# A change to a kernel

A Trainium2 kernel in Tile. Each change is traced through the code before it is run; then its result is given, and at the end why.

## The inputs

From the reference program:

~~~python
D_MODEL = 1024
BATCH = 1
SEQ = 512
DEPTH = 2
GRID_W = 64
Q_BLOCK = 128
ROPE_THETA = 10000.0
EPS = 1e-6
GQA_HEADS = 8
GQA_KV_HEADS = 2
GQA_GROUP = GQA_HEADS // GQA_KV_HEADS
GQA_HEAD_DIM = 64
GQA_WIDTH = GQA_HEADS * GQA_HEAD_DIM
GQA_KV_WIDTH = GQA_KV_HEADS * GQA_HEAD_DIM
MLA_HEADS = 8
MLA_Q_RANK = 256
MLA_KV_RANK = 128
MLA_NOPE_DIM = 64
MLA_ROPE_DIM = 32
MLA_V_DIM = 64
MLA_QK_DIM = MLA_NOPE_DIM + MLA_ROPE_DIM
MLA_WIDTH = MLA_HEADS * MLA_V_DIM
MIX_WIDTH = GQA_WIDTH + MLA_WIDTH
IN_SIZES = (GQA_WIDTH, GQA_KV_WIDTH, GQA_KV_WIDTH, MLA_Q_RANK, MLA_KV_RANK + MLA_ROPE_DIM)
IN_WIDTH = sum(IN_SIZES)
IN_OFFSETS = tuple(int(v) for v in np.cumsum(IN_SIZES)[:-1])
MEM_TOKENS = 256
MEM_HEADS = 4
MEM_HEAD_DIM = 128
MEM_WIDTH = MEM_HEADS * MEM_HEAD_DIM
N_EXPERTS = 16
EXPERT_FF = 512
EC_CAPACITY_FACTOR = 2
kernel_name = "hybrid_gqa_mla_memxattn_ecmoe_encoder"
_drawn_inputs = setup_inputs
def setup_inputs(seed: int = 0) -> dict:
    key = jax.random.key(seed)
    ks = iter(jax.random.split(key, 32))
    L = DEPTH
    def w(shape, fan_in):
        return jax.random.normal(next(ks), shape, jnp.float32) * fan_in ** -0.5
    def gain(shape):
        return 1.0 + 0.02 * jax.random.normal(next(ks), shape, jnp.float32)
    return {
        "x": jax.random.normal(next(ks), (BATCH, SEQ, D_MODEL), jnp.float32),
        "mem": jax.random.normal(next(ks), (BATCH, MEM_TOKENS, D_MODEL), jnp.float32),
        "ln_mix": gain((L, D_MODEL)),
        "w_in": w((L, D_MODEL, IN_WIDTH), D_MODEL),
        "gqa_q_norm": gain((L, GQA_HEAD_DIM)),
        "gqa_k_norm": gain((L, GQA_HEAD_DIM)),
        "mla_q_norm": gain((L, MLA_Q_RANK)),
        "mla_kv_norm": gain((L, MLA_KV_RANK)),
        "w_q_b": w((L, MLA_Q_RANK, MLA_HEADS * MLA_QK_DIM), MLA_Q_RANK),
        "w_kv_b": w((L, MLA_KV_RANK, MLA_HEADS * (MLA_NOPE_DIM + MLA_V_DIM)), MLA_KV_RANK),
        "out_norm_gqa": gain((L, GQA_WIDTH)),
        "out_norm_mla": gain((L, MLA_WIDTH)),
        "w_o": w((L, MIX_WIDTH, D_MODEL), MIX_WIDTH),
        "ln_mem": gain((L, D_MODEL)),
        "ln_mem_kv": gain((L, D_MODEL)),
        "w_mem_q": w((L, D_MODEL, MEM_WIDTH), D_MODEL),
        "w_mem_kv": w((L, D_MODEL, 2 * MEM_WIDTH), D_MODEL),
        "w_mem_o": w((L, MEM_WIDTH, D_MODEL), MEM_WIDTH),
        "ln_ffn": gain((L, D_MODEL)),
        "w_router": w((L, D_MODEL, N_EXPERTS), D_MODEL),
        "w_gate": w((L, N_EXPERTS, D_MODEL, EXPERT_FF), D_MODEL),
        "w_up": w((L, N_EXPERTS, D_MODEL, EXPERT_FF), D_MODEL),
        "w_down": w((L, N_EXPERTS, EXPERT_FF, D_MODEL), EXPERT_FF),
        "ln_final": gain((D_MODEL,)),
    }
def setup_inputs(seed=0):
    import zlib
    import numpy as np
    out = dict(_drawn_inputs(seed))
    spreads = {}
    factors = {'gqa_q_norm': 4.102,
     'gqa_k_norm': 3.811,
     'mla_q_norm': 3.646,
     'out_norm_gqa': 3.047,
     'out_norm_mla': 3.247,
     'ln_mem': 8.0,
     'ln_mem_kv': 8.0,
     'ln_ffn': 3.802,
     'ln_final': 2.922}
    for name, (base, spread) in spreads.items():
        noise = np.random.default_rng([zlib.crc32(name.encode()), seed]).standard_normal(out[name].shape)
        drawn = base * np.exp(spread * noise) if base else spread * noise
        out[name] = __import__('jax').numpy.asarray(drawn.astype(out[name].dtype))
    for name, factor in factors.items():
        out[name] = (out[name] * factor).astype(out[name].dtype)
    return out
~~~

## The kernel

This version passes the check below. Parts that the changes do not touch are left out, as marked.

~~~python
from contextlib import ExitStack
import numpy as np
import concourse.bass as bass
import concourse.tile as tile
from concourse import mybir
from concourse._compat import with_exitstack
F32 = mybir.dt.float32
F32R = mybir.dt.float32r
AF = mybir.ActivationFunctionType
ALU = mybir.AluOpType
AX = mybir.AxisListType
PSUM = bass.MemoryType.PSUM
P = 128
D = 1024
S = 512
L = 2
NB = S // P
ND = D // P
EPS = 1e-6
NE = 16
CAP = 64
FF = 512
EW_KEEP = 1
EW_A = 10
EW_B = 4
P_BUFS = 5
B4 = 10
LA = 4
@with_exitstack
def kernel_body(ctx: ExitStack, tc: tile.TileContext, a: dict, out: bass.AP):
    nc = tc.nc
    const = ctx.enter_context(tc.tile_pool(name="const", bufs=1))
    ew = ctx.enter_context(tc.tile_pool(name="ew", bufs=EW_KEEP))
    ps = ctx.enter_context(tc.tile_pool(name="ps", bufs=8, space=PSUM))
    uid = [0]
    def nm(s):
        uid[0] += 1
        return f"{s}_{uid[0]}"
    def bank():
        return ps.tile([P, 512], F32, tag="ps", name=nm("ps"))
    x = const.tile([P, NB, D], F32, name="x")
    for b in range(NB):
        nc.sync.dma_start(x[:, b, :], a["x"][b * P:(b + 1) * P, :])
    ident = const.tile([P, P], F32, name="ident")
    nc.sync.dma_start(ident, a["ident"])
    gains = const.tile([P, L, 43], F32, name="gains")
    nc.sync.dma_start(gains, a["gains"])
    mhalf = const.tile([P, 16], F32, name="mhalf")
    nc.gpsimd.memset(mhalf, -0.5)
    ones = const.tile([P, 1], F32, name="ones")
    nc.gpsimd.memset(ones, 1.0)
    qkg = const.tile([P, L, 128], F32, name="qkg")
    rope_m = const.tile([P, 2, NB, 32], F32, name="rope_m")
    wr = const.tile([P, L, ND, NE], F32, name="wr")
    iota = const.tile([P, CAP], F32, name="iota")
    ident_r = const.tile([P, P], F32R, name="ident_r")
    def late_constants():
        nc.sync.dma_start(qkg, a["qkg"])
        nc.sync.dma_start(rope_m, a["rope_m"])
        nc.sync.dma_start(wr, a["wr"])
        nc.sync.dma_start(iota, a["iota"])
        nc.vector.tensor_copy(ident_r, ident)
    G_MIX, G_MEM, G_MKV, G_FFN, G_CQ, G_CKV, G_OG, G_OM = 0, 8, 16, 24, 32, 34, 35, 39
    def gain(l, base, i):
        return gains[:, l, base + i:base + i + 1]
    def rstd(pool, ss, n, width, tag="rs"):
        v = pool.tile([P, n], F32, tag=tag + "v", name=nm("var"), bufs=2)
        nc.vector.tensor_scalar(v, ss, 1.0 / width, EPS, op0=ALU.mult, op1=ALU.add)
        r = pool.tile([P, n], F32, tag=tag, name=nm("rstd"), bufs=2)
        nc.gpsimd.tensor_tensor(out=r, in0=v, in1=mhalf[:, :n], op=ALU.pow)
        return r
    def split(dst_hi, dst_lo, src, scale=1.0):
        if isinstance(scale, float) and scale == 1.0:
            nc.scalar.copy(dst_hi, src)
            nc.vector.tensor_tensor(out=dst_lo, in0=src, in1=dst_hi.bitcast(F32), op=ALU.subtract)
        else:
            nc.scalar.activation(dst_hi, src, AF.Copy, scale=scale)
            nc.vector.scalar_tensor_tensor(out=dst_lo, in0=src, scalar=scale, in1=dst_hi.bitcast(F32),
                                           op0=ALU.mult, op1=ALU.subtract)
    class Weights:
        def __init__(self, pool, chunks):
            self.pool, self.chunks, self.made, self.i = pool, chunks, [], 0
        def get(self):
            while len(self.made) < min(self.i + 2, len(self.chunks)):
                src, nk, n = self.chunks[len(self.made)]
                raw = self.pool.tile([P, 2, 512], F32, tag="raw", name=nm("raw"), bufs=3)
                hi = self.pool.tile([P, 2, 512], F32R, tag="whi", name=nm("whi"), bufs=2)
                lo = self.pool.tile([P, 2, 512], F32R, tag="wlo", name=nm("wlo"), bufs=2)
                nc.sync.dma_start(raw[:, :nk, :n], src)
                split(hi[:, :nk, :n], lo[:, :nk, :n], raw[:, :nk, :n])
                self.made.append((hi, lo))
            self.i += 1
            return self.made[self.i - 1]
    def mm3(o, lh, ll, rh, rl, start, stop):
        nc.tensor.matmul(o, lh, rh, start=start, stop=False)
        nc.tensor.matmul(o, ll, rh, start=False, stop=False)
        nc.tensor.matmul(o, lh, rl, start=False, stop=stop)
    def square_sum(ss, src, n):
        j = const.tile([P, 512], mybir.dt.bfloat16, tag="junk", name=nm("junk"), bufs=1)
        nc.scalar.activation(j[:, :n], src, AF.Square, accum_out=ss)
    class Norm:
        def __init__(self, src):
            self.src = src
            self.ss = const.tile([P, NB, 2], F32, tag="nss", name=nm("nss"), bufs=2)
        def half(self, b, n):
            square_sum(self.ss[:, b, n:n + 1], self.src(b)[:, n * 512:(n + 1) * 512], 512)
        def rstd(self, b, r=None):
            v = const.tile([P, 2], F32, tag="nv", name=nm("nv"), bufs=2)
            nc.vector.tensor_scalar(v[:, 0:1], self.ss[:, b, 0:1], 1.0 / D, EPS, op0=ALU.mult, op1=ALU.add)
            nc.vector.scalar_tensor_tensor(out=v[:, 1:2], in0=self.ss[:, b, 1:2], scalar=1.0 / D, in1=v[:, 0:1],
                                           op0=ALU.mult, op1=ALU.add)
            if r is None:
                r = const.tile([P, 1], F32, tag="nr", name=nm("nr"), bufs=4)
            nc.gpsimd.tensor_tensor(out=r, in0=v[:, 1:2], in1=mhalf[:, :1], op=ALU.pow)
            return r
        def apply(self, b, dst):
            nc.vector.tensor_scalar(dst, self.src(b), self.rstd(b), None, op0=ALU.mult)
    def x_norm():
        return Norm(lambda b: x[:, b, :])
    def softmax_exp(pool, s, n, groups=1):
        m = pool.tile([P, groups], F32, tag="smm", name=nm("smm"), bufs=6)
        nc.vector.tensor_reduce(out=m, in_=s.rearrange("p (g n) -> p g n", g=groups), axis=AX.X, op=ALU.max, negate=True)
        p = pool.tile([P, 512], F32, tag="P", name=nm("P"), bufs=P_BUFS)
        z = pool.tile([P, groups], F32, tag="smz", name=nm("smz"), bufs=6)
        for g in range(groups):
            nc.scalar.activation(p[:, g * n:(g + 1) * n], s[:, g * n:(g + 1) * n], AF.Exp,
                                 bias=m[:, g:g + 1], accum_out=z[:, g:g + 1])
        return p, z
    def softmax_div(pool, p, z, n, groups=1):
        rz = pool.tile([P, groups], F32, tag="smr", name=nm("smr"), bufs=6)
        nc.vector.reciprocal(out=rz, in_=z)
        for g in range(groups):
            pg = p[:, g * n:(g + 1) * n]
            nc.vector.tensor_scalar(pg, pg, rz[:, g:g + 1], None, op0=ALU.mult)
    ks2 = [[2 * i, 2 * i + 1] for i in range(4)]
    next_norm = x_norm()
    for b in range(NB):
        for n in range(2):
            next_norm.half(b, n)
    for l in range(L):
        core_s, mix_s = ExitStack(), ExitStack()
        cp = core_s.enter_context(tc.tile_pool(name=f"core{l}", bufs=1, reuse_waits="tile"))
        ap = mix_s.enter_context(tc.tile_pool(name=f"mix{l}", bufs=1, reuse_waits="tile"))
        def b4(shape, dt, n):
            return cp.tile(shape, dt, tag="b4", name=nm(n), bufs=B4)
# ... lines 146 to 154 left out
        W = Weights(cp, chunks)
        def gemm_tok(his, los, ks, n, mid=(), post=()):
            acc = [bank() for _ in range(NB)]
            nk = sum(len(k) for k in ks)
            for ci, kk in enumerate(ks):
# ... lines 160 to 166 left out
                if ci in post:
                    post[ci]()
            return acc
        def transposed(xn, nblk, base, kper):
            his, los = [], []
            for d in range(ND):
                if d % kper == 0:
                    th = b4([P, kper, nblk * P], F32R, "hTh")
                    tl = b4([P, kper, nblk * P], F32R, "hTl")
                pt = bank()
                for b in range(nblk):
                    nc.tensor.transpose(pt[:, b * P:(b + 1) * P], xn(b)[:, d * P:(d + 1) * P], ident)
                split(th[:, d % kper, :], tl[:, d % kper, :], pt[:, :nblk * P], gain(l, base, d))
                his.append(th[:, d % kper, :])
                los.append(tl[:, d % kper, :])
            return his, los
        def x_transposed(norm, base):
            xn = cp.tile([P, NB, D], F32, tag="xn", name=nm("xn"))
            for b in range(NB):
                norm.apply(b, xn[:, b, :])
            return transposed(lambda b: xn[:, b, :], NB, base, 2)
        his, los = x_transposed(next_norm, G_MIX)
        tabs = {}
        def rope_tables():
            if l == 0:
                late_constants()
            rope_g = ap.tile([P, 2, NB, 64], F32, tag="rope", name=nm("rope_g"))
            nc.sync.dma_start(rope_g, a["rope_g"])
            for nme, goff, sc in (("q", 0, 0.125), ("k", 64, 1.0)):
                g1 = ap.tile([P, 64], F32, tag="g1" + nme, name=nm("g1"))
                nc.gpsimd.tensor_scalar(g1, qkg[:, l, goff:goff + 64], sc, None, op0=ALU.mult)
                tcos = ap.tile([P, NB, 64], F32, tag="tc" + nme, name=nm("tc"))
                tsin = ap.tile([P, NB, 64], F32, tag="ts" + nme, name=nm("ts"))
                nc.gpsimd.tensor_tensor(out=tcos, in0=rope_g[:, 0], in1=g1.unsqueeze(1).broadcast_to([P, NB, 64]),
                                        op=ALU.mult)
                for hf in range(2):
                    o = slice(hf * 32, hf * 32 + 32)
                    i = slice(32 - hf * 32, 64 - hf * 32)
                    nc.gpsimd.tensor_tensor(out=tsin[:, :, o], in0=rope_g[:, 1, :, o],
                                            in1=g1[:, i].unsqueeze(1).broadcast_to([P, NB, 32]), op=ALU.mult)
                tabs[nme] = (tcos, tsin)
        qk = ap.tile([P, NB, 640], F32, tag="u12", name=nm("qk"))
        vg = ap.tile([P, NB, 128], F32, tag="vg", name=nm("vg"))
        cq = ap.tile([P, NB, 416], F32, tag="cq", name=nm("cq"))
        def rope_heads(pt, b, h0, nh, tab):
            w = nh * 64
            j = ap.tile([P, 384], F32, tag="rsq", name=nm("rsq"))
            nc.scalar.square(j[:, :w], pt)
            ss = ap.tile([P, 8], F32, tag="rss", name=nm("rss"), bufs=2)
            nc.vector.tensor_reduce(out=ss[:, :nh], in_=j[:, :w].rearrange("p (h d) -> p h d", d=64), axis=AX.X,
                                    op=ALU.add)
            r = rstd(ap, ss[:, :nh], nh, 64, tag=f"rr{nh}")
            tcos, tsin = tab
            pv = pt.rearrange("p (h d) -> p h d", d=64)
            t1 = ap.tile([P, 384], F32, tag="rt1", name=nm("rt1"), bufs=2)
            t1v = t1[:, :w].rearrange("p (h d) -> p h d", d=64)
            nc.vector.tensor_tensor(out=t1v, in0=pv, in1=tcos[:, b:b + 1, :].broadcast_to([P, nh, 64]), op=ALU.mult)
            t2 = ap.tile([P, 384], F32, tag="rt2", name=nm("rt2"), bufs=2)
            t2v = t2[:, :w].rearrange("p (h d) -> p h d", d=64)
            for hf in range(2):
                o = slice(hf * 32, hf * 32 + 32)
                i = slice(32 - hf * 32, 64 - hf * 32)
                nc.vector.tensor_tensor(out=t2v[:, :, o], in0=pv[:, :, i],
                                        in1=tsin[:, b:b + 1, o].broadcast_to([P, nh, 32]), op=ALU.mult)
            nc.gpsimd.tensor_tensor(out=t1[:, :w], in0=t1[:, :w], in1=t2[:, :w], op=ALU.add)
            dst = qk[:, b, h0 * 64:h0 * 64 + w].rearrange("p (h d) -> p h d", d=64)
            nc.vector.tensor_tensor(out=dst, in0=t1v, in1=r.unsqueeze(2).broadcast_to([P, nh, 64]), op=ALU.mult)
        acc_a = gemm_tok(his, los, ks2, 384, post={0: rope_tables})
        acc_b = gemm_tok(his, los, ks2, 384, post={
            b: lambda b=b: rope_heads(acc_a[b][:, 0:384], b, 0, 6, tabs["q"]) for b in range(NB)})
        def evac_b(b):
            rope_heads(acc_b[b][:, 128:256], b, 8, 2, tabs["k"])
            rope_heads(acc_b[b][:, 0:128], b, 6, 2, tabs["q"])
            nc.scalar.copy(vg[:, b, :], acc_b[b][:, 256:384])
        class Unit:
            pass
        def stage_a(u):
            u.p, u.z = softmax_exp(cp, u.pair.score(u.r, u.qb), S)
        def stage_a2(u):
            softmax_div(cp, u.p, u.z, S)
        def stage_b(u):
            if u.w % 4 == 0:
                u.pair.pt = [b4([P, NB, 256], F32, "PT") for _ in range(2)]
            u.pt = u.pair.pt
            pt = bank()
            for tb in range(NB):
                nc.tensor.transpose(pt[:, tb * P:(tb + 1) * P], u.p[:, tb * P:(tb + 1) * P], ident)
            qs = slice(u.qb % 2 * P, u.qb % 2 * P + P)
            nc.scalar.copy(u.pt[u.r][:, :, qs], pt.rearrange("p (t q) -> p t q", t=NB))
# ... lines 256 to 268 left out
        class Group:
            def __init__(self, gbase, norm=None):
                self.gbase, self.norm, self.h, self.l, self.sq = gbase, norm, [], [], None
            def add(self, o):
                t = b4([P, 2, S], F32R, "oT")
                split(t[:, 0, :], t[:, 1, :], o, gain(l, self.gbase, len(self.h)))
                self.h.append(t[:, 0, :])
                self.l.append(t[:, 1, :])
                s2 = ap.tile([P, S], F32, tag="osq", name=nm("osq"), bufs=2)
                nc.scalar.square(s2, o)
                if self.sq is None:
                    self.sq = s2
                else:
                    nc.gpsimd.tensor_tensor(out=self.sq, in0=self.sq, in1=s2, op=ALU.add)
# ... lines 283 to 301 left out
            def pieces(self):
                return [lambda n=n, b=b: self.block(n, b) for n in range(2) for b in range(NB)]
# ... lines 304 to 308 left out
        mem_norm = x_norm()
        grp_m = Group(G_OM, mem_norm)
        def prep_kk():
            kk = ap.tile([P, 2, 2, S], F32R, tag="k8", name=nm("kk"), bufs=2)
            pk = bank()
            for b in range(NB):
                nc.tensor.transpose(pk[:, b * P:(b + 1) * P], qk[:, b, 512:640], ident)
            for h in range(2):
                src = pk[h * 64:h * 64 + 64, :]
                for r in range(2):
                    split(kk[r * 64:r * 64 + 64, h, 0, :], kk[r * 64:r * 64 + 64, h, 1, :], src)
            st["kk"] = kk
        def prep_q(hp):
            pq = bank()
            for b in range(NB):
                nc.tensor.transpose(pq[:, b * P:(b + 1) * P], qk[:, b, hp * P:(hp + 1) * P], ident)
            t = ap.tile([P, 2, S], F32R, tag="qm4", name=nm("qs"), bufs=4)
            for r in range(2):
                split(t[r * 64:r * 64 + 64, r, :], t[64 - r * 64:128 - r * 64, r, :], pq[r * 64:r * 64 + 64, :])
            st["q", hp] = t
        def pair_g(hp):
            pr = Pair()
            t, kk, kvh = st["q", hp], st["kk"], hp // 2
            def score(r, qb):
                s = bank()
                for i in range(2):
                    nc.tensor.matmul(s, t[:, r, qb * P:(qb + 1) * P], kk[:, kvh, i, :], start=i == 0, stop=i == 1)
                return s
            pr.score, pr.v, pr.grp = score, (lambda r, tb: vg[:, tb, kvh * 64:kvh * 64 + 64]), grp_g
            return pr
        def kr_rows():
            km = ap.tile([P, 2, 2, S], F32R, tag="k8", name=nm("km"), bufs=2)
            pt = bank()
            for b in range(NB):
                nc.tensor.transpose(pt[:96, b * P:(b + 1) * P], cq[:, b, 320:416], ident)
            for i in range(2):
                split(km[64:96, i, 0, :], km[64:96, i, 1, :], pt[64:96, :])
            st.setdefault("km", []).append(km)
# ... lines 347 to 362 left out
        def mla_q(g, b):
            if g == 0 and b == 0:
                st["qm"] = ap.tile([P, NB, 8, 96], F32, tag="u12", name=nm("qm"))
# ... lines 366 to 376 left out
            t1 = ap.tile([P, 4, 32], F32, tag="mt1", name=nm("mt1"), bufs=2)
            t2 = ap.tile([P, 4, 32], F32, tag="mt2", name=nm("mt2"), bufs=2)
# ... lines 379 to 385 left out
        def mla_kv():
            wkh = b4([P, 2, 512], F32R, "wk")
            wvh = b4([P, 2, 512], F32R, "wv")
            raw = b4([P, 2, 512], F32, "kvraw")
            nc.sync.dma_start(raw, a["w_kv_b"][l])
            split(wkh[:, 0, :], wkh[:, 1, :], raw[:, 0, :])
            split(wvh[:, 0, :], wvh[:, 1, :], raw[:, 1, :])
            st["wkh"], st["wvh"] = wkh, wvh
            st["vm"] = ap.tile([P, NB, 512], F32, tag="vm", name=nm("vm"))
        def mla_v(b):
            acc = bank()
            bs = slice(b * P, (b + 1) * P)
            ckvT, wvh, vm = st["ckvT"], st["wvh"], st["vm"]
            mm3(acc, ckvT[:, 0, bs], ckvT[:, 1, bs], wvh[:, 0, :], wvh[:, 1, :], True, True)
            nc.scalar.copy(vm[:, b, :], acc)
        def prep_mk(hp):
            km, wkh, ckvT = st["km"][hp % 2], st["wkh"], st["ckvT"]
            pk = bank()
            hs = slice(hp * P, hp * P + P)
            mm3(pk, wkh[:, 0, hs], wkh[:, 1, hs], ckvT[:, 0, :], ckvT[:, 1, :], True, True)
            for i in range(2):
                split(km[0:64, i, 0, :], km[0:64, i, 1, :], pk[i * 64:i * 64 + 64, :])
        def prep_mq(h):
            qm = st["qm"]
            pq = bank()
            for b in range(NB):
                nc.tensor.transpose(pq[:96, b * P:(b + 1) * P], qm[:, b, h, :], ident)
            t = ap.tile([P, 2, S], F32R, tag="qm4", name=nm("qmT"), bufs=4)
            split(t[:96, 0, :], t[:96, 1, :], pq[:96, :], msc)
            st["qm", h] = t
        def pair_m(hp):
            pr = Pair()
            ts = [st["qm", 2 * hp + r] for r in range(2)]
            km, vm = st["km"][hp % 2], st["vm"]
            def score(r, qb):
                s = bank()
                bs = slice(qb * P, (qb + 1) * P)
                mm3(s, ts[r][:96, 0, bs], ts[r][:96, 1, bs], km[:96, r, 0, :], km[:96, r, 1, :], True, True)
                return s
            pr.score, pr.grp = score, grp_m
            pr.v = lambda r, tb: vm[:, tb, (2 * hp + r) * 64:(2 * hp + r) * 64 + 64]
            return pr
        hooks = {}
        def at(i, f):
            hooks.setdefault(i, []).append(f)
# ... lines 431 to 448 left out
        def mem_prelude():
            mn = [b4([P, D], F32, "mn") for _ in range(2)]
            norm = Norm(lambda b: mn[b])
            for b in range(2):
                nc.sync.dma_start(mn[b], a["mem"][:, b, :])
            for b in range(2):
                for n in range(2):
                    norm.half(b, n)
                norm.apply(b, mn[b])
            mem_in["n"] = mn
        class Stream:
            def __init__(self, makers, hooks):
                self.makers, self.hooks, self.units, self.t = makers, hooks, [], 0
                self.n = 8 * len(makers)
# ... lines 463 to 481 left out
            def finish(self):
                last = max(self.n + LA, max(self.hooks))
                while self.t <= last:
                    self.step()
        stream = Stream([lambda hp=hp: pair_g(hp) for hp in range(4)] + [lambda hp=hp: pair_m(hp) for hp in range(4)],
                        hooks)
        acc = gemm_tok(his, los, ks2, 416, mid={3: stream.step},
                       post={0: lambda: (evac_b(0), evac_b(1)), 1: lambda: (evac_b(2), evac_b(3))})
        css = ap.tile([P, 2, NB], F32, tag="css", name=nm("css"))
        for b in range(NB):
            nc.scalar.copy(cq[:, b, :], acc[b][:, 0:416])
            square_sum(css[:, 0, b:b + 1], acc[b][:, 0:256], 256)
            square_sum(css[:, 1, b:b + 1], acc[b][:, 256:384], 128)
        def mla_norm():
            rq = rstd(ap, css[:, 0, :], NB, 256, tag="rcq")
            rkv = rstd(ap, css[:, 1, :], NB, 128, tag="rckv")
            kt1 = ap.tile([P, NB, 32], F32, tag="kt1", name=nm("kt1"))
            kt2 = ap.tile([P, NB, 32], F32, tag="kt2", name=nm("kt2"))
            kr = cq[:, :, 384:416]
            nc.gpsimd.tensor_tensor(out=kt1, in0=kr, in1=rope_m[:, 0], op=ALU.mult)
            nc.gpsimd.tensor_tensor(out=kt2[:, :, 0:16], in0=kr[:, :, 16:32], in1=rope_m[:, 1, :, 0:16], op=ALU.mult)
            nc.gpsimd.tensor_tensor(out=kt2[:, :, 16:32], in0=kr[:, :, 0:16], in1=rope_m[:, 1, :, 16:32], op=ALU.mult)
            nc.gpsimd.tensor_tensor(out=kr, in0=kt1, in1=kt2, op=ALU.add)
            for b in range(NB):
                nc.vector.tensor_scalar(cq[:, b, 0:256], cq[:, b, 0:256], rq[:, b:b + 1], None, op0=ALU.mult)
                nc.vector.tensor_scalar(cq[:, b, 256:384], cq[:, b, 256:384], rkv[:, b:b + 1], None, op0=ALU.mult)
        hooks[8] = [mla_norm]
        at(62, mem_prelude)
# ... lines 510 to 517 left out
        acc = [bank() for _ in range(4)]
        for i in range(4):
            wh, wl = W.get()
            for h in range(4):
                for j in range(2):
                    k = 2 * i + j
                    hs = slice(h * P, (h + 1) * P)
                    mm3(acc[h][:, :256], wh[:, j, hs], wl[:, j, hs], mh[k], ml[k], k == 0, k == 7)
        for h in range(4):
            nc.scalar.copy(kT[:, h, :], acc[h][:, :256])
        acc = [bank() for _ in range(2)]
        for i in range(4):
            wh, wl = W.get()
            for m in range(2):
                for j in range(2):
                    k = 2 * i + j
                    ms = slice(m * P, (m + 1) * P)
                    mm3(acc[m], mh[k][:, ms], ml[k][:, ms], wh[:, j, :], wl[:, j, :], k == 0, k == 7)
        for m in range(2):
            nc.scalar.copy(vv[:, m, :], acc[m])
        his, los = x_transposed(mem_norm, G_MEM)
        acc = [bank() for _ in range(4)]
        for i in range(4):
            wh, wl = W.get()
            for h in range(4):
                for j in range(2):
                    k = 2 * i + j
                    hs = slice(h * P, (h + 1) * P)
                    mm3(acc[h], wh[:, j, hs], wl[:, j, hs], his[k], los[k], k == 0, k == 7)
        qT = []
        for h in range(4):
            if h % 2 == 0:
                t = b4([P, 2, S], F32, "qT")
            nc.scalar.activation(t[:, h % 2, :], acc[h], AF.Copy, scale=float(128 ** -0.5))
            qT.append(t[:, h % 2, :])
        oh, ol = [], []
        units = [(hp, qb) for hp in range(2) for qb in range(NB)]
        probs = {}
        pts = {}
        la = 4
        for i in range(len(units) + la):
            if i < len(units):
                hp, qb = units[i]
                s = bank()
                bs = slice(qb * P, (qb + 1) * P)
                for r in range(2):
                    nc.tensor.matmul(s[:, r * 256:r * 256 + 256], qT[2 * hp + r][:, bs], kT[:, 2 * hp + r, :],
                                     start=True, stop=True)
                probs[i] = softmax_exp(cp, s, 256, groups=2)
            if 0 <= i - 1 < len(units):
                softmax_div(cp, *probs[i - 1], 256, groups=2)
            if i - la < 0:
                continue
            hp, qb = units[i - la]
            if qb == 0:
                pts = [b4([P, 2, S], F32, "PTm") for _ in range(2)]
            p, _ = probs.pop(i - la)
            bs = slice(qb * P, (qb + 1) * P)
            pt = bank()
            for j in range(4):
                nc.tensor.transpose(pt[:, j * P:(j + 1) * P], p[:, j * P:(j + 1) * P], ident)
            nc.scalar.copy(pts[0][:, :, bs], pt[:, 0:256].rearrange("p (m q) -> p m q", m=2))
            nc.vector.tensor_copy(pts[1][:, :, bs], pt[:, 256:512].rearrange("p (m q) -> p m q", m=2))
            if qb == NB - 1:
                for r in range(2):
                    o = bank()
                    for m in range(2):
                        nc.tensor.matmul(o, vv[:, m, (2 * hp + r) * P:(2 * hp + r + 1) * P], pts[r][:, m, :],
                                         start=m == 0, stop=m == 1)
                    t = b4([P, 2, S], F32R, "oTm")
                    split(t[:, 0, :], t[:, 1, :], o)
                    oh.append(t[:, 0, :])
                    ol.append(t[:, 1, :])
        ffn_norm = x_norm()
        rs = const.tile([P, NB], F32, tag="frs", name=nm("frs"))
        wrg = cp.tile([P, ND, NE], F32, tag="wrg", name=nm("wrg"))
        nc.gpsimd.tensor_tensor(out=wrg, in0=wr[:, l],
                                in1=gains[:, l, G_FFN:G_FFN + 8].unsqueeze(2).broadcast_to([P, ND, NE]), op=ALU.mult)
        plg = bank()
        wo = {}
        def out_block(n, b):
            if b == 0:
                wo[n] = [W.get() for _ in range(2)]
            acc = bank()
            bs = slice(b * P, (b + 1) * P)
            for k in range(4):
                wh, wl = wo[n][k // 2]
                mm3(acc, oh[k][:, bs], ol[k][:, bs], wh[:, k % 2, :], wl[:, k % 2, :], k == 0, k == 3)
            xs = x[:, b, n * 512:(n + 1) * 512]
            nc.vector.tensor_tensor(out=xs, in0=acc, in1=xs, op=ALU.add)
            ffn_norm.half(b, n)
            if n == 1:
                ffn_norm.rstd(b, rs[:, b:b + 1])
        def router(b):
            xn = b4([P, D], F32, "xnr")
            nc.vector.tensor_scalar(xn, x[:, b, :], rs[:, b:b + 1], None, op0=ALU.mult)
            ht = b4([P, ND, P], F32, "rht")
            for hf in range(2):
                pt = bank()
                for i in range(4):
                    d = hf * 4 + i
                    nc.tensor.transpose(pt[:, i * P:(i + 1) * P], xn[:, d * P:(d + 1) * P], ident)
                src = pt.rearrange("p (d t) -> p d t", d=4)
                if hf == 0:
                    nc.scalar.copy(ht[:, 0:4, :], src)
                else:
                    nc.vector.tensor_copy(ht[:, 4:8, :], src)
            for d in range(ND):
                nc.tensor.matmul(plg[:, b * NE:(b + 1) * NE], ht[:, d, :], wrg[:, d, :], start=d == 0, stop=d == ND - 1)
        for n in range(2):
            for b in range(NB):
# ... lines 629 to 635 left out
        mp = moe.enter_context(tc.tile_pool(name=f"moe{l}", bufs=1, reuse_waits="tile"))
        ewa = moe.enter_context(tc.tile_pool(name=f"ewa{l}", bufs=EW_A, side="right", reuse_waits="tile"))
        xh = mp.tile([P, NB, D], F32R, name=nm("xh"))
        xl = mp.tile([P, NB, D], F32R, name=nm("xl"))
        aff = mp.tile([P, NB, NE], F32, name=nm("aff"))
        pos = mp.tile([P, 4, NB, 4], F32, name=nm("pos"))
        rt = ExitStack()
        rp = rt.enter_context(tc.tile_pool(name=f"rt{l}", bufs=1, reuse_waits="tile"))
        for b in range(NB):
            nc.scalar.activation(xh[:, b, :], x[:, b, :], AF.Copy, scale=rs[:, b:b + 1])
            t = rp.tile([P, D], F32, tag="xt", name=nm("xt"), bufs=2)
            nc.gpsimd.tensor_scalar(t, x[:, b, :], rs[:, b:b + 1], None, op0=ALU.mult)
            nc.gpsimd.tensor_tensor(out=xl[:, b, :], in0=t, in1=xh[:, b, :].bitcast(F32), op=ALU.subtract)
        lg = plg[:, 0:NB * NE].rearrange("p (b e) -> p b e", e=NE)
        mxl = rp.tile([P, NB], F32, name=nm("mxl"))
        nc.vector.tensor_reduce(out=mxl, in_=lg, axis=AX.X, op=ALU.max)
        nc.vector.tensor_tensor(out=aff, in0=lg, in1=mxl.unsqueeze(2).broadcast_to([P, NB, NE]), op=ALU.subtract)
        nc.scalar.activation(aff, aff, AF.Exp)
        zl = rp.tile([P, NB], F32, name=nm("zl"))
        nc.vector.tensor_reduce(out=zl, in_=aff, axis=AX.X, op=ALU.add)
        rzl = rp.tile([P, NB], F32, name=nm("rzl"))
        nc.vector.reciprocal(out=rzl, in_=zl)
        nc.vector.tensor_tensor(out=aff, in0=aff, in1=rzl.unsqueeze(2).broadcast_to([P, NB, NE]), op=ALU.mult)
        pT = bank()
        for b in range(NB):
            nc.tensor.transpose(pT[:NE, b * P:(b + 1) * P], aff[:, b, :], ident)
        wk = rp.tile([NE, S], F32, name=nm("wk"))
        m8 = rp.tile([NE, CAP], F32, name=nm("m8"))
        for i in range(CAP // 8):
            src = wk if i else pT[:NE, :]
            nc.vector.max(out=m8[:, 8 * i:8 * i + 8], in_=src)
            nc.vector.match_replace(out=wk, in_to_replace=m8[:, 8 * i:8 * i + 8], in_values=src, imm_value=-1.0)
        mk = wk
        nc.vector.tensor_scalar(mk, wk, -0.5, None, op0=ALU.is_le)
        cs = rp.tile([NE, S], F32, name=nm("cs"))
        nc.vector.tensor_tensor_scan(out=cs, data0=ones[:NE, :].broadcast_to([NE, S]), data1=mk, initial=0.0,
                                     op0=ALU.mult, op1=ALU.add)
        nc.vector.tensor_tensor(out=cs, in0=cs, in1=mk, op=ALU.mult)
        pp = bank()
        for b in range(NB):
# ... lines 676 to 678 left out
        ewb = moe.enter_context(tc.tile_pool(name=f"ewb{l}", bufs=EW_B, reuse_waits="tile"))
        slots = [ew] * EW_KEEP + [ewa] * EW_A + [ewb] * EW_B
        seq = [0]
        def chunk(e, c):
            t = slots[seq[0] % len(slots)].tile([P, 2048], F32, tag="ew", name=nm("ew"))
            seq[0] += 1
            nc.sync.dma_start(t, a["moe"][l, e, c])
            return t
        next_norm = x_norm()
        class Experts:
            pass
        def gather(g):
            oh = mp.tile([P, NB, 256], F32R, tag="oh", name=nm("oh"), bufs=1)
# ... lines 692 to 696 left out
            for i, e in enumerate(prs):
                e.p = 2 * g + i
                e.xg = mp.tile([P, ND, P], F32, tag="xg", name=nm("xg"), bufs=3)
            def fill(d):
                pg = bank()
                for b in range(NB):
                    nc.tensor.matmul(pg[:, :256], xh[:, b, d * P:(d + 1) * P], oh[:, b, :], start=b == 0, stop=False)
                    nc.tensor.matmul(pg[:, :256], xl[:, b, d * P:(d + 1) * P], oh[:, b, :], start=False,
                                     stop=b == NB - 1)
                for i, e in enumerate(prs):
                    nc.scalar.activation(e.xg[:, d, :], pg[:, i * P:i * P + P], AF.Copy, scale=gain(l, G_FFN, d))
            for i, e in enumerate(prs):
                e.oh = oh[:, :, i * P:i * P + P]
                e.fill = [lambda d=d: fill(d) for d in range(ND)] if i == 0 else []
            return prs
        def select(e):
            pS = bank()
            pSr = pS.bitcast(F32R)
            for b in range(NB):
                nc.tensor.transpose(pSr[:, b * P:(b + 1) * P], e.oh[:, b, :], ident_r)
            e.sel = mp.tile([P, S], F32R, tag="sel", name=nm("sel"), bufs=2)
            nc.scalar.copy(e.sel, pS)
            pgt = bank()
            for b in range(NB):
                nc.tensor.matmul(pgt[:, 0:2], e.oh[:, b, :].bitcast(F32), aff[:, b, 2 * e.p:2 * e.p + 2],
                                 start=b == 0, stop=b == NB - 1)
            e.gt = mp.tile([P, 1], F32, tag="gt", name=nm("gt"), bufs=2)
            nc.vector.tensor_copy(e.gt[0:64, :], pgt[0:64, 0:1])
            nc.vector.tensor_copy(e.gt[64:128, :], pgt[64:128, 1:2])
        def up_half(e, acc, w, kc):
            ch = [chunk(2 * e.p + i, w * 2 + kc) for i in range(2)]
            for j in range(4):
                k = kc * 4 + j
                while e.fill and len(e.fill) > ND - 3 - k:
                    e.fill.pop(0)()
                for i in range(2):
                    nc.tensor.matmul(acc[i * 64:i * 64 + 64, :], e.xg[:, k, i * 64:i * 64 + 64],
                                     ch[i][:, j * 512:(j + 1) * 512], start=k == 0, stop=k == 7)
        def hid_t(e):
            pH = bank()
            for f in range(4):
                nc.tensor.transpose(pH[:, f * P:(f + 1) * P], e.hid[:, f * P:(f + 1) * P], ident)
            e.hT = mp.tile([P, 4, P], F32, tag="hT", name=nm("hT"), bufs=1)
            nc.scalar.copy(e.hT, pH.rearrange("p (f s) -> p f s", f=4))
        def down(e):
# ... lines 742 to 752 left out
            for n in range(2):
                th = mp.tile([P, 512], F32R, tag="yh", name=nm("yh"), bufs=2)
                tl = mp.tile([P, 512], F32R, tag="yl", name=nm("yl"), bufs=2)
                split(th, tl, py[n])
                e.y.append((th, tl))
        def scatter(e):
            for n in range(2):
                ns = slice(n * 512, n * 512 + 512)
                for b in range(NB):
                    o = bank()
                    sl = e.sel[:, b * P:(b + 1) * P]
                    for i in range(2):
                        nc.tensor.matmul(o, sl, e.y[n][i], start=i == 0, stop=i == 1)
                    nc.vector.tensor_tensor(out=x[:, b, ns], in0=o, in1=x[:, b, ns], op=ALU.add)
                    if e.p == NE // 2 - 1:
                        next_norm.half(b, n)
        prev = None
        for g in range(4):
            for e in gather(g):
                ag = bank()
                up_half(e, ag, 0, 0)
                if prev is not None:
                    hid_t(prev)
                up_half(e, ag, 0, 1)
                if prev is not None:
                    down(prev)
                select(e)
                au = bank()
                up_half(e, au, 1, 0)
                if prev is not None:
                    scatter(prev)
                up_half(e, au, 1, 1)
                sg = mp.tile([P, FF], F32, tag="sg", name=nm("sg"), bufs=1)
                nc.scalar.activation(sg, ag, AF.Silu)
                nc.vector.scalar_tensor_tensor(out=sg, in0=au, scalar=e.gt, in1=sg, op0=ALU.mult, op1=ALU.mult)
                e.hid = sg
                prev = e
        hid_t(prev)
# ... lines 791 to 793 left out
    fp = ctx.enter_context(tc.tile_pool(name="fin", bufs=1))
    lnf = fp.tile([P, D], F32, name="lnf")
    nc.sync.dma_start(lnf, a["lnf"])
    for b in range(NB):
        r = next_norm.rstd(b)
        o = fp.tile([P, D], F32, tag="fo", name=nm("fo"), bufs=4)
        nc.vector.scalar_tensor_tensor(out=o, in0=x[:, b, :], scalar=r, in1=lnf, op0=ALU.mult, op1=ALU.mult)
        nc.sync.dma_start(out[b * P:(b + 1) * P, :], o)
def _rope_tables(rot):
    axis = rot // 2
    row = np.repeat(np.arange(S // 64, dtype=np.float32), 64)
    col = np.tile(np.arange(64, dtype=np.float32), S // 64)
    inv = np.float32(10000.0) ** (-np.arange(0, axis, 2, dtype=np.float32) / np.float32(axis))
    ang = np.concatenate([row[:, None] * inv[None, :], col[:, None] * inv[None, :]], axis=-1).astype(np.float32)
    c, s = np.cos(ang), np.sin(ang)
    t = np.stack([np.concatenate([c, c], -1), np.concatenate([-s, s], -1)])
    return np.ascontiguousarray(t.reshape(2, NB, P, rot).transpose(2, 0, 1, 3)).astype(np.float32)
def _layout(i):
    def kchunk(w, nk):
        l, k, n = w.shape
        return np.ascontiguousarray(w.reshape(l, k // (P * nk), nk, P, n).transpose(0, 1, 3, 2, 4))
    def cols(g):
        return g.reshape(L, -1, P)
# ... lines 817 to 852 left out
def kernel(**inputs):
    import concourse.bacc as bacc
    from concourse.bass_utils import run_bass_kernel_spmd
    arrays = _layout({k: np.asarray(v) for k, v in inputs.items()})
    nc = bacc.Bacc("TRN2", target_bir_lowering=False, num_devices=1)
    aps = {k: nc.dram_tensor(k, v.shape, mybir.dt.from_np(v.dtype), kind="ExternalInput").ap()
           for k, v in arrays.items()}
    out = nc.dram_tensor("out", (S, D), F32, kind="ExternalOutput").ap()
    with tile.TileContext(nc) as tc:
        kernel_body(tc, aps, out)
    r = run_bass_kernel_spmd(nc, [arrays], core_ids=[0])
    return r.results[0]["out"].reshape(1, S, D)
~~~

## The check

Each version is built for the chip and then run in the instruction-level simulator with its race detector on. The run must end, and the outputs must be finite and agree with the reference within bounds. A version can fail by a data race, a semaphore race, a deadlock, NaN or inf, wrong values, a read of memory that it has not written, or a refusal by the build. The simulator fills memory that was never written with NaN and refuses most reads of bytes that still belong to an earlier tile. Tile gives a tile its slot at its first write; tiles of one tag take their slots in the order in which the code first writes them, while other ready work may be reordered; a deadlock over slots is found when the kernel is built. The race detector takes semaphore waits and drains, with what follows from them, as order. Queue order serves between TensorE's matmuls and transposes, except in the row-tile case below; on another engine it does not order a compute instruction's write after an earlier compute instruction's read, whatever the distance. It also counts as data races, when nothing orders them, two engines on one PSUM bank and 32-partition quadrant, reads included; two matmuls from different row tiles of one tiling mode into one bank and quadrant; and two Pool instructions in which different Q7 cores both read or both write the same 16 partitions, the cores being counted from each operand's start partition. A wait on an engine's compute instruction covers its earlier compute instructions. Most reads of SBUF or PSUM bytes last written under another tensor's name are refused, padding included.

## Change 1, to the kernel above

~~~diff
--- before.py
+++ after.py
@@ -63,9 +63,9 @@
     G_MIX, G_MEM, G_MKV, G_FFN, G_CQ, G_CKV, G_OG, G_OM = 0, 8, 16, 24, 32, 34, 35, 39
     def gain(l, base, i):
         return gains[:, l, base + i:base + i + 1]
-    def rstd(pool, ss, n, width, tag="rs"):
+    def rstd(pool, ss, n, width, tag="rs", eps=EPS):
         v = pool.tile([P, n], F32, tag=tag + "v", name=nm("var"), bufs=2)
-        nc.vector.tensor_scalar(v, ss, 1.0 / width, EPS, op0=ALU.mult, op1=ALU.add)
+        nc.vector.tensor_scalar(v, ss, 1.0 / width, eps, op0=ALU.mult, op1=ALU.add)
         r = pool.tile([P, n], F32, tag=tag, name=nm("rstd"), bufs=2)
         nc.gpsimd.tensor_tensor(out=r, in0=v, in1=mhalf[:, :n], op=ALU.pow)
         return r
@@ -95,36 +95,38 @@
         nc.tensor.matmul(o, lh, rh, start=start, stop=False)
         nc.tensor.matmul(o, ll, rh, start=False, stop=False)
         nc.tensor.matmul(o, lh, rl, start=False, stop=stop)
-    def square_sum(ss, src, n):
+    def square_sum(ss, src, n, scale=1.0):
         j = const.tile([P, 512], mybir.dt.bfloat16, tag="junk", name=nm("junk"), bufs=1)
-        nc.scalar.activation(j[:, :n], src, AF.Square, accum_out=ss)
+        nc.scalar.activation(j[:, :n], src, AF.Square, scale=scale, accum_out=ss)
     class Norm:
         def __init__(self, src):
             self.src = src
-            self.ss = const.tile([P, NB, 2], F32, tag="nss", name=nm("nss"), bufs=2)
+            self.ss = const.tile([P, NB, 2], F32, tag="nss", name=nm("nss"), bufs=3)
+            self.v = const.tile([P, NB], F32, tag="nv", name=nm("nv"), bufs=3)
+            self.r = const.tile([P, NB], F32, tag="nr", name=nm("nr"), bufs=3)
         def half(self, b, n):
             square_sum(self.ss[:, b, n:n + 1], self.src(b)[:, n * 512:(n + 1) * 512], 512)
-        def rstd(self, b, r=None):
-            v = const.tile([P, 2], F32, tag="nv", name=nm("nv"), bufs=2)
-            nc.vector.tensor_scalar(v[:, 0:1], self.ss[:, b, 0:1], 1.0 / D, EPS, op0=ALU.mult, op1=ALU.add)
-            nc.vector.scalar_tensor_tensor(out=v[:, 1:2], in0=self.ss[:, b, 1:2], scalar=1.0 / D, in1=v[:, 0:1],
-                                           op0=ALU.mult, op1=ALU.add)
-            if r is None:
-                r = const.tile([P, 1], F32, tag="nr", name=nm("nr"), bufs=4)
-            nc.gpsimd.tensor_tensor(out=r, in0=v[:, 1:2], in1=mhalf[:, :1], op=ALU.pow)
-            return r
+        def rstd(self, b):
+            ss, v = self.ss[:, b, :], self.v[:, b:b + 1]
+            nc.vector.tensor_scalar(v, ss[:, 0:1], 1.0 / D, EPS, op0=ALU.mult, op1=ALU.add)
+            nc.vector.scalar_tensor_tensor(out=v, in0=ss[:, 1:2], scalar=1.0 / D, in1=v, op0=ALU.mult, op1=ALU.add)
+            nc.gpsimd.tensor_tensor(out=self.r[:, b:b + 1], in0=v, in1=mhalf[:, :1], op=ALU.pow)
+            return self.r[:, b:b + 1]
         def apply(self, b, dst):
             nc.vector.tensor_scalar(dst, self.src(b), self.rstd(b), None, op0=ALU.mult)
     def x_norm():
         return Norm(lambda b: x[:, b, :])
-    def softmax_exp(pool, s, n, groups=1):
+    def softmax_exp(pool, s, n, groups=1, scale=None):
         m = pool.tile([P, groups], F32, tag="smm", name=nm("smm"), bufs=6)
         nc.vector.tensor_reduce(out=m, in_=s.rearrange("p (g n) -> p g n", g=groups), axis=AX.X, op=ALU.max, negate=True)
+        if scale is not None:
+            nc.vector.tensor_scalar(m, m, scale, None, op0=ALU.mult)
         p = pool.tile([P, 512], F32, tag="P", name=nm("P"), bufs=P_BUFS)
         z = pool.tile([P, groups], F32, tag="smz", name=nm("smz"), bufs=6)
         for g in range(groups):
             nc.scalar.activation(p[:, g * n:(g + 1) * n], s[:, g * n:(g + 1) * n], AF.Exp,
-                                 bias=m[:, g:g + 1], accum_out=z[:, g:g + 1])
+                                 bias=m[:, g:g + 1], scale=1.0 if scale is None else scale,
+                                 accum_out=z[:, g:g + 1])
         return p, z
     def softmax_div(pool, p, z, n, groups=1):
         rz = pool.tile([P, groups], F32, tag="smr", name=nm("smr"), bufs=6)
@@ -180,12 +182,13 @@
                 his.append(th[:, d % kper, :])
                 los.append(tl[:, d % kper, :])
             return his, los
-        def x_transposed(norm, base):
-            xn = cp.tile([P, NB, D], F32, tag="xn", name=nm("xn"))
-            for b in range(NB):
-                norm.apply(b, xn[:, b, :])
-            return transposed(lambda b: xn[:, b, :], NB, base, 2)
-        his, los = x_transposed(next_norm, G_MIX)
+        def x_transposed(base):
+            return transposed(lambda b: x[:, b, :], NB, base, 2)
+        his, los = x_transposed(G_MIX)
+        mix_norm, ev = next_norm, ap.tile([P, NB], F32, tag="ev", name=nm("ev"))
+        for b in range(NB):
+            mix_norm.rstd(b)
+        nc.vector.tensor_scalar(ev, mix_norm.v, EPS, None, op0=ALU.mult)
         tabs = {}
         def rope_tables():
             if l == 0:
@@ -215,7 +218,7 @@
             ss = ap.tile([P, 8], F32, tag="rss", name=nm("rss"), bufs=2)
             nc.vector.tensor_reduce(out=ss[:, :nh], in_=j[:, :w].rearrange("p (h d) -> p h d", d=64), axis=AX.X,
                                     op=ALU.add)
-            r = rstd(ap, ss[:, :nh], nh, 64, tag=f"rr{nh}")
+            r = rstd(ap, ss[:, :nh], nh, 64, tag=f"rr{nh}", eps=ev[:, b:b + 1])
             tcos, tsin = tab
             pv = pt.rearrange("p (h d) -> p h d", d=64)
             t1 = ap.tile([P, 384], F32, tag="rt1", name=nm("rt1"), bufs=2)
@@ -237,7 +240,7 @@
         def evac_b(b):
             rope_heads(acc_b[b][:, 128:256], b, 8, 2, tabs["k"])
             rope_heads(acc_b[b][:, 0:128], b, 6, 2, tabs["q"])
-            nc.scalar.copy(vg[:, b, :], acc_b[b][:, 256:384])
+            nc.scalar.activation(vg[:, b, :], acc_b[b][:, 256:384], AF.Copy, scale=mix_norm.r[:, b:b + 1])
         class Unit:
             pass
         def stage_a(u):
@@ -489,9 +492,10 @@
                        post={0: lambda: (evac_b(0), evac_b(1)), 1: lambda: (evac_b(2), evac_b(3))})
         css = ap.tile([P, 2, NB], F32, tag="css", name=nm("css"))
         for b in range(NB):
-            nc.scalar.copy(cq[:, b, :], acc[b][:, 0:416])
-            square_sum(css[:, 0, b:b + 1], acc[b][:, 0:256], 256)
-            square_sum(css[:, 1, b:b + 1], acc[b][:, 256:384], 128)
+            r = mix_norm.r[:, b:b + 1]
+            nc.scalar.activation(cq[:, b, :], acc[b][:, 0:416], AF.Copy, scale=r)
+            square_sum(css[:, 0, b:b + 1], acc[b][:, 0:256], 256, r)
+            square_sum(css[:, 1, b:b + 1], acc[b][:, 256:384], 128, r)
         def mla_norm():
             rq = rstd(ap, css[:, 0, :], NB, 256, tag="rcq")
             rkv = rstd(ap, css[:, 1, :], NB, 128, tag="rckv")
@@ -535,7 +539,9 @@
                     mm3(acc[m], mh[k][:, ms], ml[k][:, ms], wh[:, j, :], wl[:, j, :], k == 0, k == 7)
         for m in range(2):
             nc.scalar.copy(vv[:, m, :], acc[m])
-        his, los = x_transposed(mem_norm, G_MEM)
+        his, los = x_transposed(G_MEM)
+        for b in range(NB):
+            mem_norm.rstd(b)
         acc = [bank() for _ in range(4)]
         for i in range(4):
             wh, wl = W.get()
@@ -563,7 +569,7 @@
                 for r in range(2):
                     nc.tensor.matmul(s[:, r * 256:r * 256 + 256], qT[2 * hp + r][:, bs], kT[:, 2 * hp + r, :],
                                      start=True, stop=True)
-                probs[i] = softmax_exp(cp, s, 256, groups=2)
+                probs[i] = softmax_exp(cp, s, 256, groups=2, scale=mem_norm.r[:, qb:qb + 1])
             if 0 <= i - 1 < len(units):
                 softmax_div(cp, *probs[i - 1], 256, groups=2)
             if i - la < 0:
@@ -589,7 +595,6 @@
                     oh.append(t[:, 0, :])
                     ol.append(t[:, 1, :])
         ffn_norm = x_norm()
-        rs = const.tile([P, NB], F32, tag="frs", name=nm("frs"))
         wrg = cp.tile([P, ND, NE], F32, tag="wrg", name=nm("wrg"))
         nc.gpsimd.tensor_tensor(out=wrg, in0=wr[:, l],
                                 in1=gains[:, l, G_FFN:G_FFN + 8].unsqueeze(2).broadcast_to([P, ND, NE]), op=ALU.mult)
@@ -607,16 +612,14 @@
             nc.vector.tensor_tensor(out=xs, in0=acc, in1=xs, op=ALU.add)
             ffn_norm.half(b, n)
             if n == 1:
-                ffn_norm.rstd(b, rs[:, b:b + 1])
+                ffn_norm.rstd(b)
         def router(b):
-            xn = b4([P, D], F32, "xnr")
-            nc.vector.tensor_scalar(xn, x[:, b, :], rs[:, b:b + 1], None, op0=ALU.mult)
             ht = b4([P, ND, P], F32, "rht")
             for hf in range(2):
                 pt = bank()
                 for i in range(4):
                     d = hf * 4 + i
-                    nc.tensor.transpose(pt[:, i * P:(i + 1) * P], xn[:, d * P:(d + 1) * P], ident)
+                    nc.tensor.transpose(pt[:, i * P:(i + 1) * P], x[:, b, d * P:(d + 1) * P], ident)
                 src = pt.rearrange("p (d t) -> p d t", d=4)
                 if hf == 0:
                     nc.scalar.copy(ht[:, 0:4, :], src)
@@ -638,15 +641,16 @@
         xh = mp.tile([P, NB, D], F32R, name=nm("xh"))
         xl = mp.tile([P, NB, D], F32R, name=nm("xl"))
         aff = mp.tile([P, NB, NE], F32, name=nm("aff"))
+        affr = mp.tile([P, NB, NE, 2], F32, name=nm("affr"))
         pos = mp.tile([P, 4, NB, 4], F32, name=nm("pos"))
         rt = ExitStack()
         rp = rt.enter_context(tc.tile_pool(name=f"rt{l}", bufs=1, reuse_waits="tile"))
         for b in range(NB):
-            nc.scalar.activation(xh[:, b, :], x[:, b, :], AF.Copy, scale=rs[:, b:b + 1])
-            t = rp.tile([P, D], F32, tag="xt", name=nm("xt"), bufs=2)
-            nc.gpsimd.tensor_scalar(t, x[:, b, :], rs[:, b:b + 1], None, op0=ALU.mult)
-            nc.gpsimd.tensor_tensor(out=xl[:, b, :], in0=t, in1=xh[:, b, :].bitcast(F32), op=ALU.subtract)
-        lg = plg[:, 0:NB * NE].rearrange("p (b e) -> p b e", e=NE)
+            nc.scalar.copy(xh[:, b, :], x[:, b, :])
+            nc.gpsimd.tensor_tensor(out=xl[:, b, :], in0=x[:, b, :], in1=xh[:, b, :].bitcast(F32), op=ALU.subtract)
+        rsb = ffn_norm.r.unsqueeze(2).broadcast_to([P, NB, NE])
+        lg = rp.tile([P, NB, NE], F32, name=nm("lg"))
+        nc.vector.tensor_tensor(out=lg, in0=plg[:, 0:NB * NE].rearrange("p (b e) -> p b e", e=NE), in1=rsb, op=ALU.mult)
         mxl = rp.tile([P, NB], F32, name=nm("mxl"))
         nc.vector.tensor_reduce(out=mxl, in_=lg, axis=AX.X, op=ALU.max)
         nc.vector.tensor_tensor(out=aff, in0=lg, in1=mxl.unsqueeze(2).broadcast_to([P, NB, NE]), op=ALU.subtract)
@@ -659,6 +663,8 @@
         pT = bank()
         for b in range(NB):
             nc.tensor.transpose(pT[:NE, b * P:(b + 1) * P], aff[:, b, :], ident)
+        nc.gpsimd.tensor_tensor(out=affr[:, :, :, 0], in0=aff, in1=rsb, op=ALU.mult)
+        nc.gpsimd.tensor_copy(affr[:, :, :, 1], rsb)
         wk = rp.tile([NE, S], F32, name=nm("wk"))
         m8 = rp.tile([NE, CAP], F32, name=nm("m8"))
         for i in range(CAP // 8):
@@ -718,11 +724,12 @@
             nc.scalar.copy(e.sel, pS)
             pgt = bank()
             for b in range(NB):
-                nc.tensor.matmul(pgt[:, 0:2], e.oh[:, b, :].bitcast(F32), aff[:, b, 2 * e.p:2 * e.p + 2],
+                nc.tensor.matmul(pgt[:, 0:4], e.oh[:, b, :].bitcast(F32),
+                                 affr[:, b, 2 * e.p:2 * e.p + 2, :].rearrange("p e c -> p (e c)"),
                                  start=b == 0, stop=b == NB - 1)
-            e.gt = mp.tile([P, 1], F32, tag="gt", name=nm("gt"), bufs=2)
-            nc.vector.tensor_copy(e.gt[0:64, :], pgt[0:64, 0:1])
-            nc.vector.tensor_copy(e.gt[64:128, :], pgt[64:128, 1:2])
+            e.gt = mp.tile([P, 2], F32, tag="gt", name=nm("gt"), bufs=2)
+            nc.vector.tensor_copy(e.gt[0:64, :], pgt[0:64, 0:2])
+            nc.vector.tensor_copy(e.gt[64:128, :], pgt[64:128, 2:4])
         def up_half(e, acc, w, kc):
             ch = [chunk(2 * e.p + i, w * 2 + kc) for i in range(2)]
             for j in range(4):
@@ -783,8 +790,8 @@
                     scatter(prev)
                 up_half(e, au, 1, 1)
                 sg = mp.tile([P, FF], F32, tag="sg", name=nm("sg"), bufs=1)
-                nc.scalar.activation(sg, ag, AF.Silu)
-                nc.vector.scalar_tensor_tensor(out=sg, in0=au, scalar=e.gt, in1=sg, op0=ALU.mult, op1=ALU.mult)
+                nc.scalar.activation(sg, ag, AF.Silu, scale=e.gt[:, 1:2])
+                nc.vector.scalar_tensor_tensor(out=sg, in0=au, scalar=e.gt[:, 0:1], in1=sg, op0=ALU.mult, op1=ALU.mult)
                 e.hid = sg
                 prev = e
         hid_t(prev)
~~~

### Trace

1. Hunks in order.
- `rstd` gains `eps`, which may be an AP.
- `square_sum` gains `scale`.
- `Norm` owns `ss`, `v` and `r` (const tags nss, nv, nr, three slots each).
- `softmax_exp` gains `scale`.
- `x_transposed` transposes raw `x`, and tag xn goes. `ev` [P,4] is new in `ap`.
- `rope_heads` passes `ev[:, b:b+1]`.
- `vg`, `cq` and `css` take `mix_norm.r`.
- Memory attention transposes raw `x` and uses `mem_norm.r` in its softmax.
- `frs` goes; `router` loses `xn`.
- `xh`/`xl` hold raw `x`; `lg` becomes an SBUF tile in `rp`; `affr` [P,4,16,2] is new in `mp`.
- `select` reads four columns and `gt` is [P,2]. Silu and the product use its two columns.

2. Norm algebra. `rstd(b)` writes `v[:, b]` = ss0/D + EPS, then adds ss1/D in place, and Pool writes `r[:, b]` = v^-0.5. The in-place step has out equal to in1 on one [P,1] column, so no element is written before its own read. Tile tracks the DVE to Pool dependency on `v`. The second DVE operation reads the first one's result on the same engine; both go through tile `v`, so a wait is generated there as for the old `v[:, 0:1]`.

3. Does skipping `r` before q/k break the head norm? The raw head is h/r. The result wanted is h/sqrt(mean(h²)+EPS), which is raw/sqrt(mean(raw²)+EPS/r²). Since 1/r² = v, the added term is EPS·v, exactly `ev`. Is all of `mix_norm.v` written before `tensor_scalar(ev, mix_norm.v, EPS, ...)`? The loop runs b = 0, 1, 2, 3 before it, so all four columns are. In `rstd` op0 takes an immediate and op1 a [P,1] fp32 operand, which is a legal scalar on VectorE. With nh = 6, column b serves all six heads of token block b, and b matches `acc_a[b]`.

4. v, cq and css. `vg` gets acc_b·r, with tokens on partitions, so `r[:, b]` is the right token. `cq` likewise. Square computes (r·raw)², so `css` equals the old sum, and `mla_norm` adds a plain EPS to correctly scaled data. ScalarE takes a [P,1] scale, and the Trainium skill's ScalarE page gives func(scale·in+bias). The rope part of `cq`, columns 384:416, is inside 0:416 and is scaled too.

5. Memory softmax. Queries of block qb lie on the partitions of `s`, and `bs` selects the same qb as `mem_norm.r[:, qb:qb+1]`. `m` = -max(raw), then m·r; r is positive, so the maximum stays the maximum. Exp gets r·s + m. Could rounding of m matter with gains of 8? The exponent shift is common to a row and to z, so the division cancels it. For i = 0, 3, 7 qb is 0, 3, 3, all within four columns. Each group g uses its own column of m and the shared r. `mem_norm.rstd(b)` is called for all b before the first score. The halves of `mem_norm` are called in the omitted `block`, unchanged.

6. Could the three Norm slots deadlock or be reused too early? First writes in layer 0 are mix, then the prelude norm (in the stream), mem, ffn, and next. Next's `ss` needs the prelude's, finished at `apply`. In layer 1, next's `v` and `r` are first written there and need the prelude's, done. Layer 1's prelude needs mem 0, last read in the memory softmax. Mem 1 needs ffn 0, last read by `affr`. If mem and prelude swap places, the same distances hold. After layer 1 the final norm again follows finished ones. No tile waits for a later reader.

7. Raw `x` as transpose source. `x` is fp32 in SBUF, ident is fp32, and the destination is an fp32 bank, so the operands are legal. Later writes to `x` (block, out_block, scatter) must follow these reads, and Tile records those through tile `x`. In layer 0 the x loads are DMAs with tracked waits. The split applies `gain` on the transposed side, where d is the partition, correct without r. The router's `b4` use falls from two tiles per block to one, with nothing holding the missing one.

8. Router logits. `plg` is raw x times wrg; `lg` = plg·r with r broadcast over 16 experts, the old logits up to rounding. VectorE has one PSUM input and one SBUF input. Could top-64 selection change? Only for affinities within rounding of one another; both versions carry such rounding, and the tokens' gaps are generally far larger. A small risk remains.

9. MoE. `xh` is written as F32R by ScalarE, and `xl` = x − xh by Pool as F32R, both SBUF. Gathered data is raw, and ag = raw gate. `affr[..., 0]` = aff·r and `affr[..., 1]` = r, each [P,4,16] with element step 2, written by Pool with no PSUM operand. Both columns are complete before `select`. For p = 0 the four columns are e0(aff·r), e0(r), e1(aff·r), e1(r); p = 7 reads experts 14 and 15, the last two. Rows 0:64 take columns 0:2, rows 64:128 take 2:4, so slot halves match `up_half`'s `i * 64`. Silu(r·ag) and (au·aff·r) give r exactly once each. The gather of r is fp32 with a one-hot operand, so it is not rounded to F32R.

10. Does the +512 bytes of `affr` fit? Bytes per partition with 32-byte padding.
- const: x 16384, ident 512, gains 352, mhalf 64, ones 32, qkg 1024, rope_m 1024, wr 1024, iota 256, ident_r 512, junk 1024, Norm tiles 288, together 22496.
- ew, ewa, ewb: 15·8192 = 122880.
- mp: xh+xl 32768, aff 256, affr 512, pos 256, oh 4096, xg 12288, sel 4096, gt 64, hT 2048, sg 2048, yh+yl 8192, together 66624.

The sum is 212000, against about 208 KiB (about 212,800), leaving about 800. Const's net change is zero: frs −32, nss +32, nv +32, nr −32. The Trainium skill gives the limit as about 208 KiB, and any tile in the omitted parts of `gather` or `down` is unseen, so this margin is narrow but positive on the printed lines. Earlier in the layer, xn frees 16384 and ev costs 32; `rp` loses 8192 and gains 256 for lg.

11. Remaining places. `rsb` refers to `ffn_norm.r`, whose four columns are written in out_block n == 1. It is in const, so closing `rt` does not disturb it. Pool's two `affr` writes start at partition 0, so each core keeps its own 16 partitions. `gt` has two slots, and its readers finish with Silu and the product of the same expert pair. The end loop takes `r = next_norm.rstd(b)`, a valid [P,1] slice, with both `ss` halves from scatter at p = 7. Whether an omitted line still names `rs` cannot be seen.

12. Weighing. The algebra closes at every deferred scale, slots rotate safely, and the operands are legal. The riskiest new access is the four-column read of `affr` in `select`, closed by the two Pool writes that fill both columns; the riskiest resource is SBUF in the expert phase, with about 800 bytes left by the printed tiles. Forecast: the version should pass, a build refusal for space being the main alternative.

Verdict before the run: it passes the check (chance of passing: 85 in 100).

### Result

The version passed the check.

## Why change 1 passed

A near version read memory that it had not written, or went out of bounds:

~~~text
RuntimeError: Attempt to read data for sbuf tensor nr_980_3710 (id: 690) accessed memory that's potentially conflicting with
  - nr_795_2861 (line 108, id: 570)
  - nr_969_3647 (line 108, id: 683)
~~~

From that version to this one:

~~~diff
--- before.py
+++ after.py
@@ -102,9 +102,9 @@
         def __init__(self, src):
             self.src = src
-            self.ss = const.tile([P, NB, 2], F32, tag="nss", name=nm("nss"), bufs=2)
+            self.ss = const.tile([P, NB, 2], F32, tag="nss", name=nm("nss"), bufs=3)
+            self.v = const.tile([P, NB], F32, tag="nv", name=nm("nv"), bufs=3)
+            self.r = const.tile([P, NB], F32, tag="nr", name=nm("nr"), bufs=3)
         def half(self, b, n):
             square_sum(self.ss[:, b, n:n + 1], self.src(b)[:, n * 512:(n + 1) * 512], 512)
-            self.v = const.tile([P, NB], F32, tag="nv", name=nm("nv"), bufs=2)
-            self.r = const.tile([P, NB], F32, tag="nr", name=nm("nr"), bufs=2)
         def rstd(self, b):
             ss, v = self.ss[:, b, :], self.v[:, b:b + 1]
~~~

The version holds because `self.v` and `self.r` are made once per `Norm`, in `__init__`. All four columns written by `rstd(b)` therefore land in one tile.

The place most exposed is the ffn norm. `out_block` calls `ffn_norm.half(b, n)` and, at n = 1, `ffn_norm.rstd(b)`. Then `rsb = ffn_norm.r.unsqueeze(2)...` reads columns 0 to 3 at once.

In the near version `half` made a new `nr` tile at every call. The calls for b = 0 to 3 at n = 1 each replaced `self.r`, and each tile got one column. The last tile had only column 3 written, so `rsb` would read columns 0 to 2 as bytes of earlier tiles. The message fits: a read of `nr_980_3710` meets bytes of `nr_795_2861` and `nr_969_3647`. It does not name the reader. `rsb` is likely, since mix and mem finish their halves before any `rstd`, and the prelude and final norms read only the column just written.

The rule, most reads of bytes last written under another tile's name are refused, comes from the stated check and the message. With three slots per tag, ffn reuses the mix slot only after `ev`, `vg`, `cq` and `css` have read it. On a chip the near version would scale logits and gates by stale values (not run).

The trace in hindsight. Step 11 decided the real risk: it says the four columns of `ffn_norm.r` "are written in out_block n == 1", and step 6 adds that the three slots rotate safely. Neither says outright that the tile must be one object across the four calls.

Recounted, the numbers agree: const 22496, weight slots 122880, `mp` 66624, total 212000, leaving about 800 of about 212,800.

Step 6 rests partly on the omitted `block` and `step`, step 10 on the omitted parts of `gather` and `down`, and step 8's gap between affinities was a guess. The pass settles those for this input, along with the doubt whether an omitted line still names `rs`.

To carry over. When per-block scratch becomes columns of one tile read whole later, check that the tile is created once before the first column is written, and that the creating call is not repeated between the column writes.
